# A change to a kernel

A Trainium2 kernel in raw Bass. Each change is traced through the code before it is run; then its result is given, and at the end why.

## The inputs

From the reference program:

~~~python
D_MODEL = 1024
BATCH = 1
SEQ = 1024
DEPTH = 2
GRID_W = 64
CTX_LEN = 256
HEAD_DIM = 64
ROPE_THETA = 10000.0
EPS = 1e-6
Q_BLOCK = 128
NEG_INF = -1e30
ATTN_SCALE = HEAD_DIM ** -0.5
A_HEADS = 8
A_KV_HEADS = 2
B_HEADS = 8
B_KV_HEADS = 2
B_WINDOW = 128
C_WIDTH = 512
C_CONV = 31
D_HEADS = 8
NA_KH = 8
NA_KW = 16
A_Q = A_HEADS * HEAD_DIM
A_KV = A_KV_HEADS * HEAD_DIM
B_Q = B_HEADS * HEAD_DIM
B_KV = B_KV_HEADS * HEAD_DIM
D_W = D_HEADS * HEAD_DIM
EVEN_WIDTHS = (A_Q, A_KV, A_KV, A_Q, B_Q, B_KV, B_KV, B_Q)
ODD_WIDTHS = (C_WIDTH, C_WIDTH, C_WIDTH, D_W, D_W, D_W, D_W)
EVEN_IN = sum(EVEN_WIDTHS)
ODD_IN = sum(ODD_WIDTHS)
EVEN_MIX = A_Q + B_Q
ODD_MIX = C_WIDTH + D_W
DEPTH_2 = 1
CHUNK = 64
N_MIXERS = 4
GLA_HEADS = 4
GLA_DK = (D_MODEL // 2) // GLA_HEADS
GLA_DV = D_MODEL // GLA_HEADS
GLA_GATE_RANK = 16
GLA_TAU = 16.0
GLA_IN = 2 * GLA_HEADS * GLA_DK + 2 * GLA_HEADS * GLA_DV + GLA_GATE_RANK
POOL_WINDOWS = (2, 4, 8, 16)
POOL_GROUPS = len(POOL_WINDOWS)
def setup_inputs(seed=0):
    out = dict(first_inputs(seed))
    for name, value in second_inputs(seed + 1).items():
        if name != "x":
            out[name + "_2"] = value
    return out
def setup_inputs(seed=0):
    import zlib
    import numpy as np
    out = dict(_drawn_inputs(seed))
    spreads = {}
    factors = {'mod_b': 3.976,
     'norm_g': 5.072,
     'a_q_gain': 8.0,
     'a_k_gain': 8.0,
     'b_sink': 8.0,
     'c_dw_b': 8.0,
     'c_ln_g': 7.54,
     'c_ln_b': 8.0,
     'd_rpb': 8.0,
     'ffn_norm_w_2': 4.266,
     'final_norm_w_2': 2.838,
     'gla_norm_w_2': 4.95,
     'ffn_conv_b_2': 4.321}
    for name, (base, spread) in spreads.items():
        noise = np.random.default_rng([zlib.crc32(name.encode()), seed]).standard_normal(out[name].shape)
        drawn = base * np.exp(spread * noise) if base else spread * noise
        out[name] = __import__('jax').numpy.asarray(drawn.astype(out[name].dtype))
    for name, factor in factors.items():
        out[name] = (out[name] * factor).astype(out[name].dtype)
    return out
~~~

## The kernel

This version passes the check below. Parts that the changes do not touch are left out, as marked.

~~~python
from contextlib import ExitStack
import concourse.bass as bass
from concourse import mybir
from concourse.alu_op_type import AluOpType as ALU
ACT = mybir.ActivationFunctionType
F32 = mybir.dt.float32
AX_X = mybir.AxisListType.X
P = 128
LAT, CTX, D = 1024, 256, 1024
TOK = LAT + CTX
KT = D // P
BANK = 512
# ... lines 13 to 15 left out
WSLOTS = 4
# ... lines 17 to 20 left out
GRID = 64
D_LOCAL = 10 * GRID
D_BASE = [min(max(2 * j - 4, 0), 6) for j in range(QT)]
D_CLASS = [0, 1, 2, 2, 2, 2, 3, 4]
MOD0 = 16
# ... lines 26 to 28 left out
GBASE, NW = {}, 0
for _n, _c in STREAM:
    GBASE[_n] = NW
    NW += _c
# ... lines 33 to 36 left out
for _n, _c in VEC:
    VOFF[_n] = NV
    NV += _c
RPB_ROWS, RPB_PAD = 20, 64
def RPB_AT(h, e):
    return RPB_PAD + (h * RPB_ROWS + e) * 31 + 15
# ... lines 43 to 49 stand in the diff
DOWN_H = 8
OD_WALL = [*range(8), *range(20, 24), *range(16, 20), *range(12, 16), *range(24, 28), *range(8, 12)]
def wall_tile(g):
    i, j = g - GBASE["od"], g - GBASE["evB"]
    if 0 <= j < len(EVB_ORDER):
        return GBASE["evB"] + EVB_WALL.index(EVB_ORDER[j])
    return GBASE["od"] + OD_WALL[i] if 0 <= i < len(OD_WALL) else g
def product_tiles():
    out = [("n0", "nrm", 0), ("mod0", "mod", 0)]
    for ph in ("evA", "evB"):
        for m in range(5):
            out.append((ph, "qk", m))
            if ph == "evA" and m >= 1:
                out.append((ph, "ssq", m - 1))
# ... lines 64 to 70 stand in the diff
    out += v[:2] + [("od", "lnm", 0)] + v[2:4] + [("od", "lnv", 0)] + v[4:]
    out += [("odO", "res", m) for m in range(2)]
    out += [("n2", "nrm", 0), ("n3", "nrm", 0)]
    out += [("gla", "glr", 0)]
    for m in range(4):
        out += [("gla", "z", m)] + [("gla", "v", 4 * m + i) for i in range(4)]
    out += [("glaO", "res", m) for m in range(2)]
# ... lines 78 to 80 left out
TILES = product_tiles()
TINDEX = {key: t for t, key in enumerate(TILES)}
EVB_ORDER = ["q0", "L0", "L1", "q1", "L2", "q2", "L3", "q3", "L4", "L5", "k", "L6", "v", "L7", "g0", "g1", "g2", "g3"]
EVB_WALL = ["q0", "q1", "q2", "q3", "k", "v", "g0", "L0", "L1", "g1", "L2", "L3", "g2", "L4", "L5", "g3", "L6", "L7"]
PARTS = [(k, c, n) for k in range(KT) for c, n in ((0, 512), (512, 512), (LAT, CTX))]
EARLY_PARTS = [x for x in PARTS if x[0] < 4 or x[1] == 0]
# ... lines 87 to 111 left out
def program(nc, wall, wdown, wglr, wgate2, vec, xl_in, xc_in, consts, ropes, bmask, dmask, rpb, out):
    with ExitStack() as ctx:
# ... lines 114 to 117 left out
        XL = sb("x_lat", [P, KT, LAT])
        XC = sb("x_ctx", [P, KT * CTX])
        XCv = XC[:, :].rearrange("p (k n) -> p k n", k=KT)
# ... lines 121 to 124 left out
        MOD = sb("modulation", [P, 2, 24, 2])
# ... lines 126 to 130 left out
        MODRAW = sb("modulation_raw", [P, 24, 2])
# ... lines 132 to 134 left out
        ps = ctx.enter_context(nc.psum_tensor("ps", [P, 8 * BANK], F32))
        def area(off, *shape):
            n = 1
            for x in shape:
                n *= x
            assert off + n <= ARENA, (off, n)
            v = A[:, off:off + n]
            if len(shape) == 2:
                v = v.rearrange("p (a b) -> p a b", a=shape[0])
            return v
        def vcol(name, i=0, n=1):
            return V[:, VOFF[name] + i:VOFF[name] + i + n]
        W = area(0, WSLOTS, KT * P).rearrange("p s (k m) -> p s k m", k=KT)
# ... lines 148 to 150 left out
        G = area(22016, KT, TOK)
# ... lines 152 to 209 left out
        GAIN23 = MODRAW[:, 0:4, :].rearrange("p a b -> p (a b)")
        UP_FIRST = [0, 6 * BANK]
        def pair_banks(q):
            if q < PAIR0["up"]:
                j = q - max(x for x in PAIR0.values() if x <= q) + (PAIR0["gla"] <= q < PAIR0["glaR"])
# ... lines 215 to 219 left out
        EV_IN = (H[:, 0:4, 0:512], H[:, 0:4, 512:LAT], H[:, 4:8, 0:512], H[:, 4:8, 512:LAT])
        EV_CTX = ps[:, 7 * BANK:8 * BANK]
        def ev_banks(j):
            return [ps[:, x * BANK:(x + 1) * BANK] for x in range(3 * j, 3 * j + 3)]
# ... lines 224 to 229 stand in the diff
            q -= PAIR0["od"]
            if q < 3:
                return "conv", U[:, q + 1, PAD:PAD + LAT], SG
            kind = ("dk", "dq", "cg", "dg")[(q - 3) // 2]
# ... lines 234 to 236 left out
        def r_step(p, product):
            n = 28 * p + 4 * product + 3
# ... lines 239 to 246 left out
        w_in = [sem(f"weights_in_slot{i}") for i in range(WSLOTS)]
        w_mod = sem("mod_weights_used")
# ... lines 249 to 251 left out
        ps_ready = sem("product_ready")
        ps_free = [sem(f"product_slot{i}_free") for i in range(2)]
# ... lines 254 to 257 left out
        x_in = [sem(f"residual_pair{i}_in") for i in range(KT // 2)]
# ... lines 259 to 268 left out
        late_mod_read = sem("late_modulation_sums_read")
        rows_in_sbuf = sem("modulation_rows_in_sbuf")
        x_done = sem("residual_written")
# ... lines 272 to 322 left out
        h_sums = sem("up_token_half_sums_ready")
        w_sums = sem("up_weight_sums_ready")
        d_ctx = sem("grid_context_keys_ready")
        u_c11 = sem("up_block11_parts_ready")
        u_u2 = sem("up_second_sum_ready")
        u_u3 = sem("up_third_sum_ready")
        u_c12 = sem("up_block12_parts_ready")
        c11_read = sem("up_block11_read")
        u_copied = sem("up_sums_copied")
        c2_read = sem("up_blocks21_22_read")
        x_added = sem("residual_first_block22_part_added")
        c12_read = sem("up_block12_read")
        def slot(t):
            return (t % 2) * SLOT
        def tile(ph, kind, i=0):
            t = TINDEX[(ph, kind, i)]
            return t, slot(t)
# ... lines 340 to 414 left out
        RES_T = [area(4096 + i * 2048, 2048).rearrange("p (k n) -> p k n", k=4) for i in range(4)]
# ... lines 416 to 441 left out
        TB, OB = 6 * BANK, 7 * BANK
# ... lines 443 to 447 left out
        def ring_of(g):
            i = g - GBASE["evO"]
            return g if i < 0 else g - 24 if i >= 32 else GBASE["evO"] + i // 4
# ... lines 451 to 453 left out
        def even_weight(ph, name):
            order = EVB_ORDER if ph == "evB" else [x for x in EVB_WALL if x[0] != "L"]
            return GBASE[ph] + order.index(name)
# ... lines 457 to 459 left out
        def late_weights(i):
            if i < 8:
                g = even_weight("evB", f"L{i}")
                return W[:, ring_of(g) % WSLOTS], (w_in[ring_of(g) % WSLOTS], 16 * (ring_of(g) // WSLOTS + 1))
            i -= 8
            return area(18560 + 1024 * (i % 3), KT, P), (late_in[i % 3], 16 * (i // 3 + 1))
        def weights_done(g):
            ph = next(n for n, c in STREAM if GBASE[n] <= g < GBASE[n] + c)
            i = g - GBASE[ph]
# ... lines 469 to 474 stand in the diff
                kind, m = name[0], int(name[1:] or 4)
                if kind == "L":
                    return late_t, m + 1
                if kind == "g":
                    return u_c12, PAIR0[ph] + m // 2 + 1
# ... lines 480 to 482 left out
            elif ph == "od" and 2 <= i < 24:
                return u_u2, PAIR0["od"] + i // 2
            elif ph == "od":
                key = (ph, "cgl" if i == 0 else "cv", 0) if i < 2 else (ph, "v", TOK // P - 1)
            elif ph == "gla" and (i < 4 or 12 <= i < 16):
                return u_u2, PAIR0["gla"] + (i // 2 if i < 4 else i // 2 - 4) + 1
# ... lines 489 to 503 left out
        def _(sp):
            for dst, src in ((V[:, :], vec), (CST[:, :], consts)):
                sp.dma_start(dst, src).then_inc(first_loads, 16)
            def load_weight(g):
                r = ring_of(g)
                if r >= WSLOTS:
                    s, v = weights_done(in_ring_at(r - WSLOTS))
                    sp.wait_ge(s, v)
                sp.dma_start(A[:, (r % WSLOTS) * 1024:(r % WSLOTS + 1) * 1024], wall[wall_tile(g)]).then_inc(w_in[r % WSLOTS], 16)
            for g in range(NW):
                if g == MOD0 + 2:
                    sp.dma_start(ROPE, ropes).then_inc(rope_in, 16)
                if g == GBASE["evO"]:
# ... lines 517 to 519 left out
                    for m in range(WSLOTS):
                        load_weight(g + 4 * m)
                    sp.wait_ge(soft["B"]["mixed"], 10)
                    for m in range(KT):
                        if m < KT // 2:
                            sp.dma_start(XCv[:, 2 * m:2 * m + 2, :], xc_in[:, 2 * m:2 * m + 2, :]).then_inc(x_in[m], 16)
                            sp.dma_start(XL[:, 2 * m:2 * m + 2, :], xl_in[:, 2 * m:2 * m + 2, :]).then_inc(x_in[m], 16)
                        for i in range(3 * m, 3 * m + 3):
                            if m:
# ... lines 529 to 536 stand in the diff
                        sp.dma_start(x_store[:, k:k + 2, :], XL[:, k:k + 2, :]).then_inc(x_saved, 16)
                if g == GBASE["odO"] + WSLOTS:
                    sp.wait_ge(x_saved, 16 * (KT // 2))
                    sp.wait_ge(d_mixed, QT)
                    for k in range(0, KT, 2):
                        sp.dma_start(XL[:, k:k + 2, :], x_store[:, k:k + 2, :]).then_inc(x_in[k // 2], 16)
                if g == GBASE["gla"] + 12:
                    sp.wait_ge(x_scaled, KT)
                    for k in range(0, KT, 2):
                        sp.dma_start(x_store[:, k:k + 2, :], XL[:, k:k + 2, :]).then_inc(x_saved, 16)
                if g == GBASE["glaO"] + 2:
                    sp.wait_ge(u_u3, PAIR0["glaR"] + 4)
                    sp.dma_start(XL[:, 0:2, :], x_store[:, 0:2, :]).then_inc(x_in[0], 16)
                if g == GBASE["glaO"] + 4:
                    for k in range(2, KT, 2):
                        sp.dma_start(XL[:, k:k + 2, :], x_store[:, k:k + 2, :]).then_inc(x_in[k // 2], 16)
                if not 0 <= g - GBASE["evO"] < 32:
                    load_weight(g)
                if g in FIRST_X:
                    k = 2 * FIRST_X.index(g)
                    sp.dma_start(XL[:, k:k + 2, :], xl_in[:, k:k + 2, :]).then_inc(x_in[k // 2], 16)
                    sp.dma_start(XCv[:, k:k + 2, :], xc_in[:, k:k + 2, :]).then_inc(x_in[k // 2], 16)
                if g in (GBASE["up"], GBASE["up"] + 1, GBASE["up"] + 2, GBASE["up"] + 3):
                    k = 2 * (g - GBASE["up"])
                    sp.wait_ge(x_done, X_BASE["n4"] + k + 2)
                    sp.dma_start(x_store[:, k:k + 2, :], XL[:, k:k + 2, :]).then_inc(x_saved, 16)
# ... lines 563 to 613 left out
        def _(pool):
            def gate_weight_sums(ph):
                for j in range(2):
                    q = PAIR0[ph] + j
                    a1, a2 = [W[:, ring_of(even_weight(ph, f"g{2 * j + x}")) % WSLOTS] for x in range(2)]
# ... lines 619 to 630 left out
                    pool.wait_ge(u_u2, q + 1)
                    pool.tensor_tensor(EV_S24, a1[:, 4:8, :], EV_S24, ALU.subtract).then_inc(w_sums, 1)
# ... lines 633 to 650 left out
                        one = total
                    pool.tensor_tensor(total, one, ring[n % len(ring)], ALU.add).then_inc(at["pooled"], 1)
            prob_sums(soft["A"])
            pool.wait_ge(soft["A"]["mixed"], 10)
# ... lines 655 to 660 stand in the diff
                s = cls % 2
                qt = D_CLASS.index(cls)
                if cls >= 2:
                    last = max(i for i in range(QT) if D_CLASS[i] == cls - 2)
# ... lines 665 to 669 left out
                if cls == 1:
                    pool.wait_ge(ps_ready, TINDEX[("od", "v", TOK // P - 1)] + 1)
# ... lines 672 to 688 left out
            for q in range(PAIR0["od"], PAIR0["od"] + OD_PAIRS):
# ... lines 690 to 692 left out
                a1, a2 = [W[:, ring_of(x) % WSLOTS] for x in (g1, g2)]
# ... lines 694 to 709 left out
            def output_weight_sums(ph):
                for q in range(PAIR0[ph], PAIR0[ph] + RES_PAIRS):
                    g = GBASE[ph] + 2 * (q - PAIR0[ph] + 1)
                    a1, a2 = W[:, ring_of(g + 1) % WSLOTS], W[:, ring_of(g) % WSLOTS]
# ... lines 714 to 735 left out
            for j in range(4):
                q, g = PAIR0["gla"] + j, GBASE["gla"] + KQ_WALL[j]
                a1, a2 = [W[:, ring_of(g + x) % WSLOTS] for x in range(2)]
# ... lines 739 to 755 left out
            for p in range(4):
                q, g = PAIR0["glaR"] + p, GBASE["gla"] + 16 + 2 * p
                a1, a2 = [W[:, ring_of(g + x) % WSLOTS] for x in range(2)]
# ... lines 759 to 771 left out
            for j in range(UP_PAIRS):
                q = PAIR0["up"] + j
                g = GBASE["up"] + 2 * (j + 1)
                a1, a2 = [W[:, ring_of(g + x) % WSLOTS] for x in range(2)]
# ... lines 776 to 811 left out
        def _(pe):
# ... lines 813 to 815 left out
            def wait_weight(g):
                pe.wait_ge(w_in[ring_of(g) % WSLOTS], 16 * (ring_of(g) // WSLOTS + 1))
            def product(key, g, rhs, chunks, k_ready=None):
                t, o = tile(*key)
                wait_weight(g)
                wait_slot(t)
                for k in range(KT):
                    if k_ready:
                        pe.wait_ge(*k_ready(k))
                    for c, n in chunks:
                        mm = pe.matmul(ps[:, o + c:o + c + n], W[:, ring_of(g) % WSLOTS, k, :], rhs(k, c, n),
                                       start=(k == 0), stop=(k == KT - 1))
                mm.then_inc(ps_ready, 1)
            def block_product(bank, weights, tokens, start):
                for k in range(4):
                    mm = pe.matmul(ps[:, bank * BANK:(bank + 1) * BANK], weights[:, k, :], tokens[:, k, :],
                                   start=(start and k == 0), stop=(k == 3), skip_group_check=True)
                return mm
            full = ((0, 512), (512, 512), (LAT, CTX))
# ... lines 835 to 891 left out
            def late_modulation(i0, n):
                if n_late[0]:
                    pe.wait_ge(late_mod_read, n_late[0])
                n_late[0] += 1
                for i in range(n):
                    pe.wait_ge(late_t, i0 + i + 1)
                    for a in range(2):
                        mm = pe.matmul(ps[:, TB + 4 * i + 2 * a:TB + 4 * i + 2 * a + 2],
                                       LATE_T[:, late_buffer(i0 + i), a * P:(a + 1) * P], ONES[:, 0:2], start=True, stop=True)
                    mm.then_inc(w_mod, 1)
            def product_part(key, g, rhs, at, part):
                t, o = tile(*key)
                k, c, n = part
                if at == 0:
                    wait_weight(g)
                    wait_slot(t)
                return pe.matmul(ps[:, o + c:o + c + n], W[:, ring_of(g) % WSLOTS, k, :], rhs(k, c, n),
                                 start=(k == 0), stop=(k == KT - 1), skip_group_check=True)
            def gate_pair(ph, j, between):
                q = PAIR0[ph] + j
                g1, g2 = [even_weight(ph, f"g{2 * j + x}") for x in range(2)]
                a1, a2 = [W[:, ring_of(g) % WSLOTS] for g in (g1, g2)]
                h11, _, h21, h22 = EV_IN
                bank0, bank1, bank2 = [3 * j + x for x in range(3)]
                b0, b1, b2 = ev_banks(j)
# ... lines 917 to 973 left out
            def output_pairs(ph, t_next):
# ... lines 975 to 980 left out
                q0 = PAIR0[ph]
                for q in range(q0, q0 + RES_PAIRS):
# ... lines 983 to 985 left out
                    a1, a2 = W[:, ring_of(g + 1) % WSLOTS], W[:, ring_of(g) % WSLOTS]
# ... lines 987 to 1010 left out
            def grid_attention(t_next):
# ... lines 1012 to 1014 left out
                def scores(u):
                    qt, j = divmod(u, HEADS // 2)
                    b0 = D_BASE[qt] * GRID
# ... lines 1018 to 1079 left out
            def soft_attention(ph, at, tail_part, tail_parts):
# ... lines 1081 to 1115 left out
                for i, (st, ahead) in enumerate(zip(at["plan"], at["plan"][1:] + [{}])):
# ... lines 1117 to 1133 left out
                    if "PV" in st:
# ... lines 1135 to 1141 left out
                        for kv in range(2):
                            for half in range(2):
# ... lines 1144 to 1146 left out
                                mm = pe.matmul(ps[r, o:o + 256], VE[:, kt, 64 * kv:64 * kv + 64], heads,
                                               start=(j == 0 and kv == 0), stop=(j == len(groups[g]["keys"]) - 1),
                                               skip_group_check=True)
# ... lines 1150 to 1176 left out
            def q_part(x):
                mm = product_part(("evB", "qk", 0), even_weight("evB", "q0"), hrow, x, PARTS[x])
                if x == len(PARTS) - 1:
                    mm.then_inc(ps_ready, 1)
            def grow(k, c, n):
                return G[:, k, c:c + n]
            def output_part(x):
# ... lines 1184 to 1186 left out
                product_part(("evO", "res", 1), GBASE["evO"] + 4, grow, x, EARLY_PARTS[x])
            even_half("evA", True)
            soft_attention("evA", soft["A"], q_part, len(PARTS))
            pe.wait_ge(soft["A"]["mixed"], 10)
# ... lines 1191 to 1206 stand in the diff
            for x, kind in enumerate(("cgl", "cv")):
                product(("od", kind, 0), g0 + x, hrow, lat, None if x else (lambda k: (h_ready, 8 + k + 1)))
            def od_last_part(q):
                pe.wait_ge(c2_read, 2 * q + 1)
                block_product(pair_banks(q)[2], OD_S[3], H[:, 4:8, 512:LAT], False).then_inc(u_c12, 1)
            for q in range(PAIR0["od"], PAIR0["od"] + OD_PAIRS):
# ... lines 1213 to 1217 left out
                a1, a2 = [W[:, ring_of(x) % WSLOTS] for x in (g1, g2)]
                b = pair_banks(q)
                if j == 1:
                    for s in range(2):
                        pe.wait_ge(ps_free[s], (TINDEX[("od", "v", 0)] + 1 - s) // 2)
                if j >= 2:
                    pe.wait_ge(c11_read, q - 1)
# ... lines 1225 to 1229 left out
                block_product(b[0], a1[:, 0:4, :], H[:, 0:4, 0:512], True).then_inc(u_c11, 1)
# ... lines 1231 to 1251 left out
                t, o = tile("od", "lnm")
# ... lines 1253 to 1259 left out
                t, o = tile("od", "lnv")
# ... lines 1261 to 1273 left out
                t, o = tile("od", "v", i)
# ... lines 1275 to 1301 left out
            def kq_product(j, between):
# ... lines 1303 to 1305 left out
                a1, a2 = [W[:, ring_of(g + x) % WSLOTS] for x in range(2)]
# ... lines 1307 to 1333 left out
                        o = tile("gla", "v", n + x)[1] + q * P
# ... lines 1335 to 1342 left out
            t, _ = tile("gla", "glr")
# ... lines 1344 to 1355 left out
            q0 = PAIR0["gla"]
# ... lines 1357 to 1361 left out
                t, o = tile("gla", "z", m)
# ... lines 1363 to 1377 left out
                    t, o = tile("gla", "v", n)
# ... lines 1379 to 1413 left out
            def r_quarter(bank, weights, tokens, k, start):
                return pe.matmul(bank, weights[:, k, :], tokens[:, k, :], start=(start and k == 0), stop=(k == 3),
                                 skip_group_check=True)
            def r_part(n):
                p, x = divmod(n, 28)
                product, k = divmod(x, 4)
                q, g = qr + p, g0 + 16 + 2 * p
                a1, a2 = [W[:, ring_of(g + x) % WSLOTS] for x in range(2)]
# ... lines 1422 to 1504 left out
                t, o = tile("glaO", "res", m)
# ... lines 1506 to 1541 left out
            for j in range(UP_PAIRS):
# ... lines 1543 to 1546 left out
                a1, a2 = [W[:, ring_of(g + x) % WSLOTS] for x in range(2)]
# ... lines 1548 to 1583 left out
            for p in range(KT // 2):
# ... lines 1585 to 1590 left out
                if p < 2:
                    pe.wait_ge(c12_read, q - 1)
                down_product(b[1], a12, d21, True, False)
                pe.wait_ge(u_copied, 3 * (q - 1))
                down_product(b[0], a11, d11, True, True).then_inc(u_c11, 1)
                pe.wait_ge(w_sums, 4 * q + 1)
                if p == 0:
                    pe.wait_ge(h_sums, h_done + 1)
                else:
                    pe.wait_ge(c12_read, q)
# ... lines 1601 to 1603 left out
                if p == 0:
                    pe.wait_ge(h_sums, h_done + 3)
                down_product(b[0], DOWN_S2, DOWN_T2, False, True).then_inc(u_u2, 1)
# ... lines 1607 to 1609 left out
                down_product(b[1], DOWN_R[0], rest[0], False, True)
                if p == 0:
                    pe.wait_ge(h_sums, h_done + 4)
                down_product(b[2], a22, DOWN_T4, True, False)
                down_product(b[2], DOWN_R[1], rest[0], False, True)
# ... lines 1615 to 1621 stand in the diff
                    pe.wait_ge(h_sums, h_done + 5)
                down_product(b[0], s3, DOWN_T3, False, True).then_inc(u_u3, 1)
                pe.wait_ge(c2_read, 2 * q + 1)
                pe.wait_ge(w_sums, 4 * q + 4)
                down_product(b[3], DOWN_S4, d22, False, False)
                down_product(b[3], DOWN_R[0], rest[1], False, True).then_inc(u_c12, 1)
            norm_sums("n5")
        @block.scalar
        def _(act):
# ... lines 1631 to 1635 left out
            def ready(ph, kind, i=0):
                t, o = tile(ph, kind, i)
                act.wait_ge(ps_ready, t + 1)
                return t, o
            used = [0]
            def squares(ph):
                for k in range(KT):
                    if ph in X_BASE:
                        act.wait_ge(x_done, X_BASE[ph] + k + 1)
                    if ph == "n0":
                        act.wait_ge(x_in[k // 2], 32)
# ... lines 1647 to 1677 left out
            def even_half(ph, first):
# ... lines 1679 to 1703 left out
                for j in range(2):
                    q = PAIR0[ph] + j
                    first_gate, second_gate = ev_gates(ph, j)
                    b0, b1, b2 = ev_banks(j)
# ... lines 1708 to 1844 left out
            t, _ = ready("gla", "glr")
# ... lines 1846 to 1851 left out
            def kq_parts(j):
                q = PAIR0["gla"] + j
                first, second = kq_pair(j)
                b0 = pair_banks(q)[0] * BANK
# ... lines 1856 to 1944 left out
            for j in range(UP_PAIRS):
                i, q = j + 1, PAIR0["up"] + j
                b0 = pair_banks(q)[0] * BANK
# ... lines 1948 to 1968 left out
        def _(dve):
# ... lines 1970 to 1984 left out
            def add_squares(ph, k):
                if k == 0 or (k == KT - 1 and ph != "n0"):
                    return
                w = TOK if ph in NORM_CTX else LAT
                dve.wait_ge(sq_ready, SQ_BASE[ph] + k + 1)
                if k >= 2:
                    dve.wait_ge(sq_used, SQU_BASE[ph] + k - 1)
                dve.tensor_tensor(NRS(ph)[:, 0:w], NRS(ph)[:, 0:w], NSQ(ph, k)[:, 0:w], ALU.add).then_inc(sq_used, 1)
                if ph == "n2":
                    dve.wait_ge(fsq_ready, k + 1)
                    if k >= 2:
                        dve.wait_ge(fsq_used, k - 1)
                    dve.tensor_tensor(NRS("n3"), NRS("n3"), NSQ("n3", k), ALU.add).then_inc(fsq_used, 1)
# ... lines 1998 to 2009 left out
            def input_sums(h11, h12, h21, h22, sums, done):
                for i in range(4):
                    input_sum(i, h11, h12, h21, h22, sums, done)
# ... lines 2013 to 2073 left out
            def kq_first_block_12(j):
                q = PAIR0["gla"] + j
                first = kq_pair(j)[0]
                b2 = pair_banks(q)[2] * BANK
# ... lines 2078 to 2080 left out
            def kq_sums(j):
                q = PAIR0["gla"] + j
                first, second = kq_pair(j)
                b0, b1, b2, b3 = [ps[:, x * BANK:(x + 1) * BANK] for x in pair_banks(q)]
# ... lines 2085 to 2108 left out
            def late_rows(i0, n):
                w = late_weights(i0)[0]
                if n == 3:
                    w = area(18560, 3, KT * P).rearrange("p t (k m) -> p t k m", k=KT)
                for i in range(i0, i0 + n):
                    s, v = late_weights(i)[1]
                    dve.wait_ge(s, v)
                    ahead = 3 if i < 11 else 6
                    if i >= ahead:
                        dve.wait_ge(w_mod, MOD0 + i - ahead + 1)
                for k in range(KT):
                    for a in range(2):
                        r = late_buffer(i0)
                        t = LATE_T[:, r, a * P:(a + 1) * P] if n == 1 else LATE_T[:, r:r + 3, a * P:(a + 1) * P]
                        x = w[:, k, :] if n == 1 else w[:, :, k, :]
                        if k == 0:
                            ins = dve.tensor_scalar(t, x, SC[:, k, a:a + 1], None, ALU.mult)
                        else:
                            dve.wait_ge(late_d, n_late_d[0] - 1)
                            ins = dve.scalar_tensor_tensor(t, x, SC[:, k, a:a + 1], t, ALU.mult, ALU.add)
                        n_late_d[0] += 1
                        ins.then_inc(late_d, 1)
                dve.wait_ge(late_d, n_late_d[0])
                dve.engine_nop().then_inc(late_t, n)
# ... lines 2133 to 2148 left out
            def even_half(ph, first):
# ... lines 2150 to 2176 left out
                for j in range(2):
                    q = PAIR0[ph] + j
                    first_gate, second_gate = ev_gates(ph, j)
                    b0, b1, b2 = ev_banks(j)
# ... lines 2181 to 2246 left out
            def soft_attention(at):
# ... lines 2248 to 2251 left out
                def subtract(n):
# ... lines 2253 to 2335 left out
            def residual_pairs(ph, gated, next_norm):
# ... lines 2337 to 2344 left out
                def finish_first(q):
                    m = 2 * (q - PAIR0[ph] + 1)
                    dve.wait_ge(u_c12, q + 1)
                    add_block(m + 1, BANK, pair_banks(q)[2], c12_read)
                    dve.wait_ge(c12_read, q + 1)
                    dve.engine_nop().then_inc(x_done, 1)
                    add_squares(next_norm, m)
                q0 = PAIR0[ph]
                for q in range(q0, q0 + RES_PAIRS):
                    m = 2 * (q - q0 + 1)
                    b = pair_banks(q)
                    if gated == 1:
                        dve.wait_ge(x_in[m // 2], 80)
                    if ph == "glaO":
                        dve.wait_ge(x_in[m // 2], 96)
                    dve.wait_ge(u_c11, q + 1)
                    add_block(m + 1, 0, b[0], u_copied)
                    dve.wait_ge(u_copied, 3 * q + 1)
                    add_block(m + 1, 0, b[1], c11_read)
                    if q > q0:
                        finish_first(q - 1)
                    dve.wait_ge(u_u2, q + 1)
                    add_block(m + 1, BANK, b[0], u_copied)
                    dve.wait_ge(u_u3, q + 1)
                    add_block(m, BANK, b[2], c2_read)
                    add_block(m, 0, b[3], c2_read)
                    dve.wait_ge(c2_read, 2 * q + 2)
# ... lines 2372 to 2386 stand in the diff
                    if gated == 1:
                        dve.wait_ge(x_in[m // 2], 80)
                    if ph == "glaO":
                        dve.wait_ge(x_in[m // 2], 96)
                    if gated is None:
                        dve.tensor_tensor(XL[:, m, :], ps[:, o:o + LAT], XL[:, m, :], ALU.add).then_inc(ps_free[t % 2], 1)
                    else:
                        if gated == 0:
                            dve.scalar_tensor_tensor(XCv[:, m, :], ps[:, o + LAT:o + TOK], MOD[:, 0, 16 + m, 1:2], XCv[:, m, :],
                                                     ALU.mult, ALU.add)
                        dve.scalar_tensor_tensor(XL[:, m, :], ps[:, o:o + LAT], MOD[:, gated, 16 + m, 0:1], XL[:, m, :],
                                                 ALU.mult, ALU.add).then_inc(ps_free[t % 2], 1)
                    dve.wait_ge(ps_free[t % 2], t // 2 + 1)
# ... lines 2400 to 2416 stand in the diff
            finish_mod(1, 24, MODRAW[:, :, :])
            norm("n1")
            dve.wait_ge(u_zero, 2)
            dve.wait_ge(x_saved, 16 * (KT // 2))
            dve.wait_ge(h_ready, 16)
            input_sums(H[:, 0:4, 0:512], H[:, 0:4, 512:LAT], H[:, 4:8, 0:512], H[:, 4:8, 512:LAT], (T1, T2, T3, T4), SUMS0["od"])
            t, o = ready("od", "cv")
            dve.wait_ge(sig_ready, 1)
            dve.tensor_tensor(U[:, 0, PAD:PAD + LAT], ps[:, o:o + LAT], SG, ALU.mult).then_inc(ps_free[t % 2], 1)
            dve.wait_ge(ps_free[t % 2], t // 2 + 1)
            dve.engine_nop().then_inc(u_done, 1)
            conv_at = [0]
            def conv_steps(n):
                for _ in range(n):
# ... lines 2431 to 2445 left out
            def od_first_block_12(q):
                kind, first, _ = od_pair(q)
                b2 = pair_banks(q)[2] * BANK
# ... lines 2449 to 2455 left out
            for q in range(PAIR0["od"], PAIR0["od"] + OD_PAIRS):
                j = q - PAIR0["od"]
                kind, first, second = od_pair(q)
                b0, b1, b2, b3 = [ps[:, x * BANK:(x + 1) * BANK] for x in pair_banks(q)]
# ... lines 2460 to 2620 left out
            for j in range(UP_PAIRS):
                i, q = j + 1, PAIR0["up"] + j
                b0, b1, b2, b3 = [ps[:, x * BANK:(x + 1) * BANK] for x in pair_banks(q)]
# ... lines 2624 to 2627 left out
                if j == UP_PAIRS - 1:
                    dve.tensor_tensor(DOWN_T1, d12, d11, ALU.subtract).then_inc(h_sums, 1)
                    dve.wait_ge(h_sums, h_done + 1)
                    dve.tensor_tensor(DOWN_T2[:, 0:4, :], d22[:, 0:4, :], DOWN_T1[:, 0:4, :], ALU.subtract).then_inc(h_sums, 1)
                dve.wait_ge(u_copied, 3 * q + 3)
                dve.tensor_tensor(C_SECOND[:, 512:1024], b2, C_SECOND[:, 0:512], ALU.add).then_inc(c2_read, 1)
# ... lines 2634 to 2636 left out
                dve.wait_ge(u_c12, q + 1)
                dve.wait_ge(u_copied, 3 * q + 2)
                dve.tensor_tensor(c[:, 512:1024], b2, c[:, 512:1024], ALU.add).then_inc(c12_read, 1)
                conv(2 * i, c, 2 * i + 2)
            gate_product(UP_T // 2 - 1)
            dve.tensor_tensor(DOWN_T2[:, 4:8, :], d22[:, 4:8, :], DOWN_T1[:, 4:8, :], ALU.subtract).then_inc(h_sums, 1)
            def add_half(tile_no, c, bank):
                x = XL[:, tile_no, c:c + BANK]
                return dve.tensor_tensor(x, ps[:, bank * BANK:(bank + 1) * BANK], x, ALU.add)
            def down_first_block_12(q):
                m = 2 * (q - PAIR0["down"])
                dve.wait_ge(u_c12, q + 1)
                dve.wait_ge(u_copied, 3 * q + 2)
                add_half(m + 1, BANK, down_banks(q)[3]).then_inc(c12_read, 1)
                dve.wait_ge(c12_read, q + 1)
                dve.wait_ge(c11_read, q + 1)
                dve.engine_nop().then_inc(x_done, 1)
# ... lines 2654 to 2660 stand in the diff
                dve.wait_ge(u_c11, q + 1)
                add_half(m + 1, 0, b[0]).then_inc(u_copied, 1)
                if p == 0:
                    dve.wait_ge(h_sums, h_done + 3)
                    dve.wait_ge(w_sums, 4 * q)
                    dve.tensor_tensor(DOWN_T4, d21, DOWN_T2, ALU.subtract).then_inc(h_sums, 1)
                    dve.tensor_tensor(DOWN_T3, d22, d12, ALU.subtract).then_inc(h_sums, 1)
                dve.wait_ge(u_u2, q + 1)
                add_half(m, BANK, b[3]).then_inc(c2_read, 1)
                add_half(m + 1, BANK, b[0]).then_inc(u_copied, 1)
                if p == KT // 2 - 1:
                    for k in range(KT - 2):
                        add_squares("n5", k)
                dve.wait_ge(u_u3, q + 1)
                dve.wait_ge(u_copied, 3 * q + 1)
                add_half(m + 1, 0, b[1]).then_inc(c11_read, 1)
                dve.wait_ge(c2_read, 2 * q + 1)
                add_half(m, BANK, b[0]).then_inc(x_added, 1)
                add_half(m, 0, b[0]).then_inc(u_copied, 1)
                dve.wait_ge(x_added, added + 1)
                add_half(m, BANK, b[4]).then_inc(x_added, 1)
                dve.wait_ge(u_copied, 3 * q + 3)
                add_half(m, 0, b[2]).then_inc(c2_read, 1)
                dve.wait_ge(x_added, added + 2)
# ... lines 2685 to 2689 left out
def kernel(**inputs):
# ... lines 2691 to 2707 left out
    od = tiles(x["od_w_in"][0])
    cv, cgl, cg, dq, dk, dv, dg = (od[4 * i:4 * i + 4] for i in range(7))
    gla = tiles(x["gla_w_in_2"][0][:, :3072])
# ... lines 2711 to 2769 left out
~~~

## The check

Each version is built for the chip and then run in the instruction-level simulator with its race detector on. The run must end, and the outputs must be finite and agree with the reference within bounds. A version can fail by a data race, a semaphore race, a deadlock, NaN or inf, wrong values, a read of memory that it has not written, or a refusal by the build. The simulator fills memory that was never written with NaN and refuses most reads of bytes that still belong to an earlier tile.

## Change 1, to the kernel above

~~~diff
--- before.py
+++ after.py
@@ -43,7 +43,7 @@
 OD_PAIRS, UP_PAIRS = 11, UP_T // 2 - 1
 RES_PAIRS = 3
 PAIR0, SUMS0, _q = {}, {}, 0
-for _i, (_n, _c) in enumerate([("evA", 2), ("evB", 2), ("od", OD_PAIRS), ("odO", RES_PAIRS), ("gla", 4), ("glaR", 4), ("glaO", RES_PAIRS),
+for _i, (_n, _c) in enumerate([("evA", 2), ("evB", 2), ("evO", 3), ("od", OD_PAIRS), ("odO", RES_PAIRS), ("gla", 4), ("glaR", 4), ("glaO", RES_PAIRS),
                                ("up", UP_PAIRS), ("down", 4)]):
     PAIR0[_n], SUMS0[_n] = _q, 4 * _i
     _q += _c
@@ -64,7 +64,7 @@
         out += [(ph, "v", i) for i in range(TOK // P)]
         if ph == "evA":
             out.append((ph, "ssq", 4))
-    out += [("evO", "res", m) for m in range(KT)]
+    out += [("evO", "res", m) for m in range(2)]
     out += [("n1", "nrm", 0)]
     out += [("od", "cgl", 0), ("od", "cv", 0)]
     v = [("od", "v", i) for i in range(TOK // P)]
@@ -224,6 +224,11 @@
         def ev_gates(ph, j):
             m = (0 if ph == "evA" else 4) + 2 * j
             return G[:, m, :], G[:, m + 1, :]
+        EVO_IN = (G[:, 0:4, 0:512], G[:, 0:4, 512:LAT], G[:, 4:8, 0:512], G[:, 4:8, 512:LAT])
+        EVO_S1, EVO_S24, EVO_S3 = [area(14336 + i * BANK, BANK).rearrange("p (k m) -> p k m", k=4) for i in range(3)]
+        def evo_banks(p):
+            b = tile("evO", "res", p % 2)[1] // BANK
+            return [b, b + 1, b + 2]
         def down_banks(q):
             return [5, 6, 7, 3, 4] if (q - PAIR0["down"]) % 2 else [0, 1, 2, 3, 4]
         def od_pair(q):
@@ -469,6 +474,8 @@
             if ph == "mod0":
                 return w_mod, i + 1
             if ph == "evO":
+                if i >= 8:
+                    return u_c12, PAIR0[ph] + (i - 8) // 8 + 1
                 return ps_ready, TINDEX[(ph, "res", i // 4)] + 1
             if ph in ("evA", "evB"):
                 name = EVB_ORDER[i] if ph == "evB" else [x for x in EVB_WALL if x[0] != "L"][i]
@@ -529,8 +536,8 @@
                                 sp.wait_ge(late_t, 8 + 3 * m)
                             sp.dma_start(late_weights(8 + i)[0], wall[g + 4 * m + 1 + i % 3].rearrange("p (k m) -> p k m", k=KT))\
                               .then_inc(late_in[i % 3], 16)
-                        if 1 <= m <= WSLOTS:
-                            load_weight(g + 4 * (m + 3))
+                        for x in {1: (4,), 2: (5,), 4: (6, 7)}.get(m, ()):
+                            load_weight(g + 4 * x)
                 if g == GBASE["od"] + 2:
                     sp.wait_ge(hn, 2 * KT)
                     for k in range(0, KT, 2):
@@ -655,6 +662,22 @@
             gate_weight_sums("evB")
             prob_sums(soft["B"])
             pool.wait_ge(soft["B"]["mixed"], 10)
+            for p in range(3):
+                q, g = PAIR0["evO"] + p, GBASE["evO"] + 8 * (p + 1)
+                a2, a1 = [W[:, ring_of(g + 4 * x) % WSLOTS] for x in range(2)]
+                for x in range(2):
+                    r = ring_of(g + 4 * x)
+                    pool.wait_ge(w_in[r % WSLOTS], 16 * (r // WSLOTS + 1))
+                if p:
+                    pool.wait_ge(u_c12, q)
+                pool.tensor_tensor(EVO_S1, a2[:, 0:4, :], a2[:, 4:8, :], ALU.add).then_inc(w_sums, 1)
+                pool.tensor_tensor(EVO_S3, a1[:, 0:4, :], a2[:, 0:4, :], ALU.subtract).then_inc(w_sums, 1)
+                pool.wait_ge(w_sums, 4 * q + 1)
+                pool.tensor_tensor(EVO_S24, EVO_S1, a1[:, 0:4, :], ALU.subtract).then_inc(w_sums, 1)
+                pool.wait_ge(w_sums, 4 * q + 3)
+                pool.wait_ge(u_u2, q + 1)
+                pool.tensor_tensor(EVO_S24, a1[:, 4:8, :], EVO_S24, ALU.subtract).then_inc(w_sums, 1)
+            pool.wait_ge(u_c12, PAIR0["evO"] + 3)
             pool.memset(U[:, :, 0:PAD], 0.0).then_inc(u_zero, 1)
             pool.memset(U[:, :, PAD + LAT:LAT + 2 * PAD], 0.0).then_inc(u_zero, 1)
             def bias(cls):
@@ -1191,16 +1214,52 @@
             even_half("evB", False)
             soft_attention("evB", soft["B"], output_part, len(EARLY_PARTS))
             pe.wait_ge(soft["B"]["mixed"], 10)
-            for m in range(KT):
-                if m == 1:
-                    late = [x for x in PARTS if x not in EARLY_PARTS]
-                    for x in late:
-                        mm = product_part(("evO", "res", 1), GBASE["evO"] + 4, grow, len(EARLY_PARTS), x)
-                    mm.then_inc(ps_ready, 1)
+            product(("evO", "res", 0), GBASE["evO"], grow, full)
+            late = [x for x in PARTS if x not in EARLY_PARTS]
+            for x in late:
+                mm = product_part(("evO", "res", 1), GBASE["evO"] + 4, grow, len(EARLY_PARTS), x)
+            mm.then_inc(ps_ready, 1)
+            late_modulation(8, 3)
+            o11, _, o21, o22 = EVO_IN
+            ot1, ot3, ot4 = RES_T[0], RES_T[2], RES_T[3]
+            ot2 = RES_T[1]
+            for p in range(3):
+                q, g = PAIR0["evO"] + p, GBASE["evO"] + 8 * (p + 1)
+                a2, a1 = [W[:, ring_of(g + 4 * x) % WSLOTS] for x in range(2)]
+                b0, b1, b2 = evo_banks(p)
+                wait_weight(g)
+                wait_weight(g + 4)
+                if p < 2:
+                    t = TINDEX[("evO", "res", p)]
+                    pe.wait_ge(ps_free[t % 2], t // 2 + 1)
                 else:
-                    product(("evO", "res", m), GBASE["evO"] + 4 * m, grow, full)
-                if m:
-                    late_modulation(5 + 3 * m, 3)
+                    pe.wait_ge(u_copied, 3 * (q - 1))
+                    pe.wait_ge(c2_read, 2 * (q - 1))
+                    pe.wait_ge(c12_read, q - 1)
+                block_product(b0, a1[:, 0:4, :], o11, True)
+                block_product(b1, a1[:, 4:8, :], o21, True).then_inc(u_c11, 1)
+                late_modulation(8 + 3 * (2 * p + 1), 3)
+                if p == 0:
+                    pe.wait_ge(h_sums, SUMS0["evO"] + 4)
+                pe.wait_ge(w_sums, 4 * q + 1)
+                block_product(b2, EVO_S1, ot1, True)
+                pe.wait_ge(u_copied, 3 * q + 1)
+                pe.wait_ge(w_sums, 4 * q + 3)
+                block_product(b0, EVO_S24, ot2, False).then_inc(u_u2, 1)
+                if p:
+                    pe.wait_ge(x_added, 2 * p)
+                for x, w in enumerate((a2, a1)):
+                    for k in range(KT):
+                        pe.matmul(EV_CTX[:, x * CTX:(x + 1) * CTX], w[:, k, :], G[:, k, LAT:TOK], start=(x == 0 and k == 0),
+                                  stop=(k == KT - 1), skip_group_check=True)
+                pe.wait_ge(u_copied, 3 * q + 2)
+                block_product(b0, EVO_S3, ot3, False)
+                pe.wait_ge(c11_read, q + 1)
+                block_product(b1, a2[:, 4:8, :], ot4, True).then_inc(u_u3, 1)
+                late_modulation(8 + 3 * (2 * p + 2), 3)
+                pe.wait_ge(c2_read, 2 * q + 1)
+                pe.wait_ge(w_sums, 4 * q + 4)
+                block_product(b2, EVO_S24, o22, False).then_inc(u_c12, 1)
             late_modulation(8 + 3 * (KT - 1), 3)
             norm_sums("n1")
             g0 = GBASE["od"]
@@ -1615,7 +1674,7 @@
                 if p == 0:
                     pe.wait_ge(u_copied, 3 * q)
                 else:
-                    pe.wait_ge(x_added, 2 * RES_PAIRS + 2 * p)
+                    pe.wait_ge(x_added, 6 + 2 * RES_PAIRS + 2 * p)
                 down_product(b[4], DOWN_R[1], rest[1], True, True)
                 pe.wait_ge(u_copied, 3 * q + 2)
                 if p == 0:
@@ -2372,15 +2431,66 @@
                     add_block(m, BANK, b[0], x_added)
                     add_block(m, 0, b[0], u_copied)
                     dve.wait_ge(u_copied, 3 * q + 3)
-                    dve.wait_ge(x_added, q - q0 + (RES_PAIRS if ph == "glaO" else 0) + 1)
+                    dve.wait_ge(x_added, 6 + q - q0 + (RES_PAIRS if ph == "glaO" else 0) + 1)
                     dve.engine_nop().then_inc(x_done, 1)
                     add_squares(next_norm, m - 1)
                 finish_first(q0 + RES_PAIRS - 1)
                 add_squares(next_norm, KT - 1)
+            def late_copy(m):
+                dve.wait_ge(w_mod, MOD0 + 8 + 3 * m + 3)
+                dve.tensor_copy(MODRAW[:, 3 * m:3 * m + 3, :],
+                                ps[:, TB:TB + 12].rearrange("p (m a d) -> p m a d", a=2, d=2)[:, :, :, 0])\
+                   .then_inc(late_mod_read, 1)
+            def even_output_pairs():
+                def add_gated(tile_no, c, bank):
+                    x = XL[:, tile_no, c:c + BANK]
+                    return dve.scalar_tensor_tensor(x, ps[:, bank * BANK:(bank + 1) * BANK], MOD[:, 0, 16 + tile_no, 0:1], x,
+                                                    ALU.mult, ALU.add)
+                def add_context(tile_no, x):
+                    xc = XCv[:, tile_no, :]
+                    return dve.scalar_tensor_tensor(xc, EV_CTX[:, x * CTX:(x + 1) * CTX], MOD[:, 0, 16 + tile_no, 1:2], xc,
+                                                    ALU.mult, ALU.add)
+                for p in range(3):
+                    q, m = PAIR0["evO"] + p, 2 * p + 2
+                    b0, b1, b2 = evo_banks(p)
+                    dve.wait_ge(x_in[m // 2], 64)
+                    dve.wait_ge(u_c11, q + 1)
+                    add_gated(m + 1, 0, b0).then_inc(u_copied, 1)
+                    dve.wait_ge(u_copied, 3 * q + 1)
+                    add_gated(m + 1, 0, b1).then_inc(c11_read, 1)
+                    late_rows(11 + 3 * m, 3)
+                    dve.wait_ge(u_u2, q + 1)
+                    add_gated(m, BANK, b2).then_inc(c2_read, 1)
+                    add_gated(m + 1, BANK, b0).then_inc(u_copied, 1)
+                    if p:
+                        add_squares("n1", m - 2)
+                    add_squares("n1", m - 1)
+                    dve.wait_ge(u_u3, q + 1)
+                    dve.wait_ge(c2_read, 2 * q + 1)
+                    add_gated(m, BANK, b0).then_inc(x_added, 1)
+                    add_gated(m, 0, b0).then_inc(u_copied, 1)
+                    dve.wait_ge(u_copied, 3 * q + 3)
+                    add_gated(m, 0, b1).then_inc(c2_read, 1)
+                    late_copy(m)
+                    if m < KT - 2:
+                        late_rows(14 + 3 * m, 3)
+                    dve.wait_ge(u_c12, q + 1)
+                    add_gated(m + 1, BANK, b2).then_inc(c12_read, 1)
+                    add_context(m, 0)
+                    add_context(m + 1, 1).then_inc(x_added, 1)
+                    dve.wait_ge(c2_read, 2 * q + 2)
+                    dve.wait_ge(c12_read, q + 1)
+                    dve.wait_ge(x_added, 2 * p + 2)
+                    dve.engine_nop().then_inc(x_done, 1)
+                    dve.engine_nop().then_inc(x_done, 1)
+                    late_copy(m + 1)
+                add_squares("n1", KT - 2)
+                add_squares("n1", KT - 1)
             def residual(ph, gated, next_norm):
                 if ph == "evO":
+                    input_sums(*EVO_IN, RES_T, SUMS0["evO"])
                     late_rows(8, 3)
-                for m in range(2 if ph in PAIR0 else KT):
+                for m in range(2):
                     t, o = ready(ph, "res", m)
                     if gated == 0:
                         dve.wait_ge(x_in[m // 2], 64)
@@ -2400,17 +2510,13 @@
                     dve.engine_nop().then_inc(x_done, 1)
                     if m:
                         add_squares(next_norm, m - 1)
-                    if ph == "evO" and m < KT - 1:
+                    if ph == "evO":
                         late_rows(11 + 3 * m, 3)
-                    if ph == "evO":
-                        dve.wait_ge(w_mod, MOD0 + 8 + 3 * m + 3)
-                        dve.tensor_copy(MODRAW[:, 3 * m:3 * m + 3, :],
-                                        ps[:, TB:TB + 12].rearrange("p (m a d) -> p m a d", a=2, d=2)[:, :, :, 0])\
-                           .then_inc(late_mod_read, 1)
-                if ph in PAIR0:
+                        late_copy(m)
+                if ph == "evO":
+                    even_output_pairs()
+                else:
                     residual_pairs(ph, gated, next_norm)
-                else:
-                    add_squares(next_norm, KT - 1)
             dve.wait_ge(late_mod_read, 4)
             residual("evO", 0, "n1")
             dve.wait_ge(late_mod_read, 4 + KT)
@@ -2654,7 +2760,7 @@
             for p in range(KT // 2):
                 q, m = PAIR0["down"] + p, 2 * p
                 b = down_banks(q)
-                added = 2 * RES_PAIRS + 2 * p
+                added = 6 + 2 * RES_PAIRS + 2 * p
                 if p:
                     down_first_block_12(q - 1)
                 dve.wait_ge(x_in[p], 112)
~~~

### Trace

1. Hunks in order.
 - `PAIR0`/`SUMS0` gain `("evO", 3)`, so every later pair base moves by 3 and every later sum base by 4.
 - `evO` product tiles drop from 8 to 2.
 - New views: `EVO_IN` over `G`, `EVO_S1/S24/S3` at arena 14336 to 15872, and `evo_banks`.
 - `weights_done` for `evO` tiles 2 to 7 uses `u_c12`.
 - SP reloads evO tiles 4 to 7 at loop trips 1, 2, 4, 4.
 - Pool forms weight sums and clears the `U` pads later.
 - PE runs three seven-product pairs, context products in bank 7, and late modulation in bank 6.
 - The two `x_added` thresholds of `down`, and that of `residual_pairs`, rise by 6.
 - DVE gains `late_copy`, `even_output_pairs`, and input sums into `RES_T`.

2. Bases. evA and evB hold pairs 0 to 3, so evO has q = 4, 5, 6 and od starts at 7. Each evO pair must supply `u_c11`, `u_u2`, `u_u3`, `u_c12`, `c11_read` and `c12_read` once, `u_copied` three times, `c2_read` twice and `w_sums` four times. The printed lines give exactly these. `input_sums` supplies four `h_sums`, from `SUMS0["evO"]` = 8. `x_added` rises twice per evO pair, six in all, which matches the added 6 in all three places. Counts close.

3. Tiles. Six tiles are removed, an even number, so later slot parity holds. A remaining printed use of `("evO","res",m)` with m above 1 is not seen: `weights_done` tests i >= 8 first, and `i // 4` is then 0 or 1.

4. Do the products give the right sums? a1 is tile m+1, a2 is tile m.
 - b0 = a11·h11 and b1 = a12·h21; both are added to (m+1, first half).
 - S1 = a21+a22, S2 = S1−a11, S3 = a11−a21, S4 = a12−S2 follow from the Pool lines.
 - b2 = S1·T1; b0 += S2·T2 gives U2; b0 += S3·T3 gives U3.
 - (m, second) = S1T1 + U3; (m+1, second) = U2 + S1T1 + S4h22; (m, first) = U3 + a22·T4.
 - These are the right Winograd combinations when T4 = h21−T2, which is the form `DOWN_T4` prints. The body of `input_sum` is left out; od uses the same order of four sums.

5. Can PSUM banks collide?
 - p = 0 waits for `ps_free` of res 0, p = 1 for res 1.
 - p = 2 returns to the first slot and waits `u_copied` 15, `c2_read` 10, `c12_read` 5: all of pair 4's reads of b0, b1, b2.
 - Within a pair, S2T2 waits `u_copied, 3 * q + 1`, S3T3 waits 3q+2, the new b1 waits `c11_read, q + 1`, and S4h22 waits `c2_read, 2 * q + 1`. Each is the DVE read of that bank.
 - DVE's b2 read after `u_u2` follows an earlier PE product; the Trainium skill's TensorE page says matmuls complete in program order.
 No unguarded bank is left.

6. Bank 7. The context products use `start=(x == 0 and k == 0)`; the second 256 columns carry no start. The Trainium skill's PSUM page says the first start clears bits for the whole bank, so the second group's first write overwrites. The first group runs to its end before, so nothing is lost. Reuse waits `x_added` 2 and 4, raised by the second `add_context`. The first use follows `mixed` 10.

7. Weights and the ring. Tiles 4, 5 replace 0, 1 after `ps_ready`; 6, 7 replace 2, 3 after `u_c12` 5; od tiles 0 to 3 replace 4 to 7 after `u_c12` 6 and 7. Pool's reads of a slot end before `w_sums` 4q+4, which PE waits for before the product that raises `u_c12`. The S buffers are rewritten after `u_c12, q`, and S24 in place after `u_u2`. Closed.

8. Does the late chain deadlock?
 - PE groups run 8, 11, 14, 17, 20, 23, 26, 29, the last after the pairs.
 - DVE rows run 8, 11, 14 in `residual`; p=0: 17 and 20; p=1: 23 and 26; p=2: 29.
 - SP trip 4 waits `late_t` 20 (rows 17 in p=0), issues rows 20 to 22, then waits `u_c12` 5. DVE needs rows 20 to 22 before its `u_c12` wait; they were issued first.
 - `late_copy(1)` needs group 11, which PE issues after p=0's first two products, needing the weights of tiles 2 and 3 and `ps_free`.
 - Group 14 needs `late_mod_read` 6, given by that copy. `late_copy(3)` needs group 17, in p=1, whose tiles 4 and 5 are loaded and whose slot is free.
 - Middle trip: rows 23 need SP trip 5, `late_t` 23, after tiles 6, 7 are issued: met.
 - Last: `late_copy(7)` waits group 29, which needs `late_t` 32 and copy 6: met. The total is 4+8, the later threshold `4 + KT`. No cycle.

9. Residual hazards on DVE. (m+1, first): second add after `u_copied` 3q+1. (m, second): after `c2_read` 2q+1. (m, first): after 3q+3. (m+1, second) likewise follows 3q+3. `x_done` follows `c2_read` 2q+2, `c12_read` and `x_added` 2p+2; `c11_read` is covered because PE waits for it before `u_u3`. `x_in` 64 covers both XL and XC. `add_squares` at p=1 takes 2 and 3, with `x_done` 4 by then; p=2 takes 4, 5; the end takes 6 and 7.

10. Could the norm overwrite pair 6's banks? `n1` shares the first slot. Its final squares need the `x_done` raised after pair 6's bank reads. Its exact PE waits are left out, but its completed sum needs `add_squares` 6.

11. Does `input_sums` read G before the attention's last gate write lands? Printed before it is only `late_mod_read` 4. If the first sum is T1, as in `down`, it reads `G[:, 0:4]`, the evA rows finished long before; T2 onwards follows completed DVE work. The end of DVE's `soft_attention` and `input_sum` are left out, so this closes only on that reading.

12. Arena. `RES_T` covers 4096 to 12288, S 14336 to 15872, late weights 18560 to 21632, G from 22016: mutually disjoint, and off W at 0 to 4096. `U` clearing now waits for `u_c12` 7. The places of `LATE_T`, the norm squares and evB buffers are left out.

13. No printed fault remains. The riskiest access is the DVE read of G into `RES_T` at the start of evO, closed by in-order work behind the first sum; next is p=2's reuse of the first slot, closed by its three waits. The forecast is a pass, with the unseen arena map as the main doubt.

Verdict before the run: it passes the check (chance of passing: 75 in 100).

### Result

The version passed the check.

## Why change 1 passed

A near version deadlocked:

~~~text
DeadlockException: Deadlock detected!
simulate(): machine quiescent with 9 timeline(s) still parked — deadlock:
  Core 0: DVE waits for PE, PE waits for DVE.
  Core 0: DVE is stuck at I-13241 (TensorTensor, kernel.py:2051): squares_summed (Sem145) is 8 and must be >= 9. PE I-5260 (Matmult, kernel.py:1324) would add 1, but comes 535 instructions after I-4612, where PE is stuck; 25 more instructions would add to it.
[cut]
~~~

From that version to this one:

~~~diff
--- before.py
+++ after.py
@@ -2463,7 +2463,7 @@
                     add_gated(m, BANK, b2).then_inc(c2_read, 1)
                     add_gated(m + 1, BANK, b0).then_inc(u_copied, 1)
-                    add_squares("n1", m - 1)
                     if p:
                         add_squares("n1", m - 2)
+                    add_squares("n1", m - 1)
                     dve.wait_ge(u_u3, q + 1)
                     dve.wait_ge(c2_read, 2 * q + 1)
~~~

The tightest place is the order of the square sums. `add_squares` runs `dve.wait_ge(sq_used, SQU_BASE[ph] + k - 1)` for k >= 2, and its own addition then raises `sq_used`. For n1, k = 0 returns at once, so k = 1 supplies the first count and k = 3 needs two, the second of them from k = 2. In the passing version p = 1 calls `add_squares("n1", m - 2)` (k = 2) and then `add_squares("n1", m - 1)` (k = 3). p = 2 runs 4, 5, and the end runs 6.

The near version called m - 1 first. At p = 1, k = 3 waited for an increment that only the next DVE call, k = 2, could give on that pass. The message fits: DVE is stuck at a TensorTensor with `squares_summed` at 8, needing 9. n0 adds for k = 1 to 7, seven counts, and n1's k = 1 makes 8. That this name is `sq_used` and that the base is 7 are likely, since both lines are left out.

The PE matmul the message offers comes after the point where PE is itself stuck. The missing count is the DVE's own, behind its own wait. The deciding rule comes from the code, a counted wait on one in-order queue; the message supports it.

The trace in hindsight. Step 9 comes nearest: it gives 2 then 3 at p = 1, and 4 then 5 at p = 2, the order that matters. It tests them only against `x_done`; the `sq_used` wait inside `add_squares` is never quoted, so the risk the near version met was not closed.

One false phrase, in step 9: "the end takes 6 and 7". `add_squares("n1", KT - 1)` returns at once for n1, so only 6 adds.

Step 8's recount holds, but its "No cycle" covers the late-modulation chain alone. Steps 4, 10, 11 and 12 rest on left-out lines (`input_sum`, n1's PE waits, the end of soft attention, the arena map). The pass settles these doubts for the simulator, not for the chip.

To carry over. When calls to a helper that waits on its own running count are moved or split over a software-pipelined loop, list the index each trip passes and check that every count awaited was raised by an earlier call on that queue.
